# A change to a kernel

A Trainium2 kernel in Tile. Each change is traced through the code before it is run; then its result is given, and at the end why.

## The inputs

From the reference program:

~~~python
D_MODEL = 1024
BATCH = 1
SEQ = 1024
DEPTH = 1
DEC_BATCH = 8
DEC_SEQ = 1
PAST_LEN = 8192
PAGE_SIZE = 128
MIX_W = D_MODEL
POOL_W = MIX_W // 2
RWKV_W = MIX_W - POOL_W
POOL_WINDOWS = (2, 4, 8, 16)
N_POOL_GROUPS = len(POOL_WINDOWS)
POOL_GC = POOL_W // N_POOL_GROUPS
POOL_BUF = max(POOL_WINDOWS) - 1
HEAD_DIM = 64
N_HEADS = RWKV_W // HEAD_DIM
W_LORA = 64
A_LORA = 64
G_LORA = 128
SHIFT_W = 3 * RWKV_W + W_LORA + A_LORA + G_LORA
IN_W = POOL_W + SHIFT_W
D_FF = 4 * D_MODEL
RMS_EPS = 1e-6
GN_EPS = 64e-5
NORM_EPS = 1e-12
kernel_name = 'hymba_pool_rwkv7_decode_step'
_first_inputs = setup_inputs
_narrow_inputs = setup_inputs
~~~

The reference program's inputs, by name, type and shape:

~~~text
x_prompt: float32 [1, 1024, 1024]
x_sample: float32 [8, 1, 1024]
state_wkv: float32 [1, 8, 8, 64, 64]
state_shift: float32 [1, 8, 1, 1792]
state_pool: float32 [1, 8, 15, 512]
norm1_g: float32 [1, 1024]
w_in: float32 [1, 1024, 2304]
shift_mu: float32 [1, 1792]
pool_w: float32 [1, 4, 128, 128]
pool_scale: float32 [1, 512]
w0: float32 [1, 512]
w_lora_up: float32 [1, 64, 512]
a0: float32 [1, 512]
a_lora_up: float32 [1, 64, 512]
g_lora_up: float32 [1, 128, 512]
k_k: float32 [1, 512]
k_a: float32 [1, 512]
r_k: float32 [1, 8, 64]
ln_x_g: float32 [1, 512]
ln_x_b: float32 [1, 512]
w_out: float32 [1, 1024, 1024]
norm2_g: float32 [1, 1024]
w_up: float32 [1, 1024, 4096]
w_down: float32 [1, 4096, 1024]
norm_f_g: float32 [1024]
~~~

## The kernel

This version passes the check below.

~~~python
from contextlib import ExitStack
import numpy as np
import concourse.bass as bass
from concourse import mybir
F32 = mybir.dt.float32
F32R = mybir.dt.float32r
AF = mybir.ActivationFunctionType
ALU = mybir.AluOpType
AX = mybir.AxisListType
PSUM = bass.MemoryType.PSUM
DRAM = bass.MemoryType.DRAM
P = 128
D = 1024
NP = 1024
NDEC = 8
T = NP + NDEC
BLK = [(0, 512), (512, 260), (772, 260)]
SEG = [(0, 256), (256, 256), (512, 256), (768, 264)]
HALF = [(0, 512), (512, 520)]
KT = D // P
NJ = 14
BIG = 1.0e38
LEAD = 600
LEADX = 300
LEADS = 1000
LEADW = 0
LEADE = 200
LEADI = 500
LEADJ = 500
NMA = 4
NRKV = 2
NWR = 4
NWH = 6
NX = 2
QUEUE = 1
ORDER = """R0 S0 R1 S1 P00 I0 Q P01 C0 I1 P02 C1 R2 S2 R3 T S3 L I2 R4 C2 I3 R5 C3 S4 S5 I4 R6 C4 I5 R7 C5 S6 S7 I6 P10 C6 I7 P11 P12 D"""
NBV = 4
NSEG = 4
V_G1, V_MU, V_PS, V_A0, V_KK, V_KA, V_RK, V_LG, V_LB, V_G2, V_GF, V_W0 = 0, 8, 22, 26, 30, 34, 38, 42, 46, 50, 58, 66
NVEC = 70
C_ID, C_MS, C_BO, C_CJ, C_ON, C_D = 0, 128, 256, 384, 512, 640
C_RC = C_D + 520
NCONST = C_RC + 64
def shape_constants():
    c = np.zeros((P, NCONST), np.float32)
    p = np.arange(P)
    s = p % 64
    c[:, C_ID:C_ID + 128] = np.eye(P)
    t = np.arange(64)
    c[:, C_MS:C_MS + 64] = s[:, None] < t[None, :]
    c[:, C_MS + 64:C_MS + 128] = s[:, None] <= t[None, :]
    same = (p[:, None] // 64) == (p[None, :] // 64)
    c[:, C_BO:C_BO + 128] = same
    c[:, C_CJ:C_CJ + 128] = np.eye(P) - same / 64.0
    c[:, C_ON:C_ON + 128] = 1.0
    c[:, C_D:C_D + 520] = np.arange(520) % 65 > 0
    for g, w in enumerate((2, 4, 8, 16)):
        c[:, C_RC + 16 * g:C_RC + 16 * g + 16] = 1.0 / np.minimum(w, np.arange(16) + 1)
    return c
class Unit:
    def __init__(self, hp, half):
        self.hp, self.half = hp, half
        self.nm = f"{hp}_{half}"
class Block:
    def __init__(self, n):
        self.q, self.b = n // 2 % 2, n % 2 + 2 * (n // 4)
        self.nm = f"{self.q}_{self.b}"
        self.U, self.AR, self.RB, self.BKT = {}, {}, {}, {}
def build(nc, tc, I, O, dbg=None):
    with ExitStack() as ctx:
        _build(ctx, nc, tc, I, O, dbg or {})
def _build(ctx, nc, tc, I, O, dbg):
    V, A, PE, SY, GP = nc.vector, nc.scalar, nc.tensor, nc.sync, nc.gpsimd
    def f32(ap):
        return ap.bitcast(F32)
    def act(out, in_, func=AF.Copy, bias=0.0, scale=1.0, **k):
        A.activation(out, in_, func, bias=bias, scale=scale, **k)
    def open_pool(stack, name, bufs=1, **k):
        return stack.enter_context(tc.tile_pool(name=name, bufs=bufs, **k))
    R = (slice(0, 64), slice(64, 128))
    QM = (A, GP, SY)[QUEUE]
    A.preload_act_table_set("natural_log_exp_and_others")
    cp = open_pool(ctx, "const")
    wp = open_pool(ctx, "weights")
    ps_d = open_pool(ctx, "psd", 2, space=PSUM)
    ps_m = open_pool(ctx, "psm", 2, space=PSUM)
    dr = open_pool(ctx, "scratch", space=DRAM)
    mix_d = [[dr.tile([P, HALF[i][1]], F32, name=f"mix{k}_{i}") for i in range(2)] for k in range(KT)]
    cst = cp.tile([P, NCONST], F32, name="cst")
    vec = cp.tile([P, NVEC], F32, name="vec")
    SY.dma_start(vec, I["vecs"])
    ident = cst[:, C_ID:C_ID + 128]
    MS = cst[:, C_MS:C_MS + 128]
    BO = cst[:, C_BO:C_BO + 128]
    CJ = cst[:, C_CJ:C_CJ + 128]
    ON = cst[:, C_ON:C_ON + 128]
    DM = cst[:, C_D:C_D + 520]
    col = lambda base, i: vec[:, base + i:base + i + 1]
    sm = cp.tile([P, 4], F32, name="sm")
    for i, v in enumerate((1e-6, 1e-12, 64e-5, -0.5)):
        V.memset(sm[:, i:i + 1], v)
    EPS6, EPS12, EPSG, MHALF = (sm[:, i:i + 1] for i in range(4))
    ona = cp.tile([P, 26], F32, name="ona")
    omu, oka, na0, nw0 = ona[:, 0:14], ona[:, 14:18], ona[:, 18:22], ona[:, 22:26]
    V.tensor_scalar(omu, vec[:, V_MU:V_MU + 14], -1.0, 1.0, ALU.mult, ALU.add)
    V.tensor_scalar(oka, vec[:, V_KA:V_KA + 4], -1.0, 1.0, ALU.mult, ALU.add)
    V.tensor_scalar(nw0, vec[:, V_W0:V_W0 + 4], -1.0, None, ALU.mult)
    V.tensor_scalar(na0, vec[:, V_A0:V_A0 + 4], -1.0, None, ALU.mult)
    def rstd(out, ps, ms, tmp):
        act(ms, ps, AF.Identity, bias=EPS6, scale=1.0 / D)
        act(tmp, ms, AF.Ln)
        act(out, tmp, AF.Exp, scale=-0.5)
        V.tensor_tensor(tmp, out, out, op=ALU.mult)
        V.scalar_tensor_tensor(tmp, tmp, -0.5, ms, ALU.mult, ALU.mult)
        V.scalar_tensor_tensor(out, tmp, 1.5, out, ALU.add, ALU.mult)
    def sigm(out, in_, bias, scale, last_bias=0.0):
        act(out, in_, AF.Exp, bias=bias, scale=scale)
        V.tensor_scalar(out, out, BIG, None, ALU.min)
        act(out, out, AF.Ln, bias=1.0)
        act(out, out, AF.Exp, scale=-1.0, bias=last_bias)
    def weights(src, into=None):
        out = []
        n = int(np.prod(src.shape[1:]))
        for o in range(0, n, 512):
            w = min(512, n - o)
            raw = wp.tile([P, 512], F32, tag="wr", name="wr", bufs=NWR)
            if len(src.shape) > 2:
                GP.dma_start(raw.rearrange("p (m c) -> p m c", c=P), src)
            else:
                GP.dma_start(raw[:, :w], src[:, o:o + w])
            if into:
                h, l = into
            else:
                h = wp.tile([P, 512], F32R, tag="wh", name="wh", bufs=NWH)
                l = wp.tile([P, 512], F32R, tag="wl", name="wl", bufs=NWH)
            with tc.high_priority(offset=LEADW):
                act(h[:, :w], raw[:, :w])
                V.tensor_tensor(l[:, :w], raw[:, :w], f32(h[:, :w]), op=ALU.subtract)
            out += [(h[:, c:c + P], l[:, c:c + P]) for c in range(0, w, P)]
        return out
    def gemm(ps, w, ops):
        n = 3 * len(ops)
        i = 0
        for (h, l), (mh, ml) in zip(w, ops):
            for lhs, rhs in ((h, mh), (h, ml), (l, mh)):
                PE.matmul(ps, lhs, rhs, start=i == 0, stop=i == n - 1)
                i += 1
    st_left, st_x, st_s = ExitStack(), ExitStack(), ExitStack()
    zp = open_pool(st_left, "zp", reuse_waits="tile")
    rcp = open_pool(st_left, "rcp", reuse_waits="tile")
    ps_c = open_pool(st_left, "psc", 1, space=PSUM)
    pcs = ps_c.tile([P, 512], F32, name="pcs")
    ps_i = open_pool(st_left, "psi", 1, space=PSUM)
    ps_y = open_pool(st_left, "psy", 2, space=PSUM)
    s1 = open_pool(st_s, "s1", reuse_waits="tile")
    pp = open_pool(st_x, "pp", side="right", reuse_waits="tile")
    xp = open_pool(st_x, "xp", side="right", reuse_waits="tile")
    big = lambda nm, t="u0": pp.tile([P, 536], F32, tag="p" + t, name=nm)
    X = {}
    def token_block(b):
        c0, n = SEG[b]
        xh = xp.tile([P, KT, 264], F32R, tag="xh", name=f"xh{b}", bufs=NX)
        xl = xp.tile([P, KT, 264], F32R, tag="xl", name=f"xl{b}", bufs=NX)
        rs = xp.tile([P, 264], F32, tag="rs", name=f"rs{b}", bufs=NX)
        X[b] = (xh, xl, rs)
        acc = big(f"acc{b}", "f" if b % 2 else "e")[:, :512].rearrange("p (k t) -> p k t", k=2)
        raw = []
        def parts(k):
            if b == 0:
                xr = big(f"xr{b}_{k}", ("u0", "u1", "d0", "d1")[k // 2])
            elif b == 1:
                xr = s1.tile([P, 512 if k > 2 else 520], F32, tag=("w", "a", "t", "kk")[k // 2], name=f"xr{b}_{k}")
            else:
                xr = wp.tile([P, 512], F32, tag="wr", name=f"xr{b}_{k}", bufs=NWR)
            xr = xr[:, :512].rearrange("p (k t) -> p k t", k=2)
            raw.append(xr)
            SY.dma_start(xr, I["xT"][:, k:k + 2, c0:c0 + 256])
            for i in range(2):
                x, g, h = xr[:, i, :], col(V_G1, k + i), xh[:, k + i, :256]
                act(h, x, scale=g)
                V.scalar_tensor_tensor(xl[:, k + i, :256], x, g, f32(h), ALU.mult, ALU.subtract)
        def square(k):
            xr = raw[k // 2]
            if k:
                act(xr, xr, AF.Square)
                V.tensor_tensor(acc, acc, xr, op=ALU.add)
            else:
                act(acc, xr, AF.Square)
        for k in range(0, KT, 2):
            parts(k)
            if b > 1:
                square(k)
            if b == 0 and k == 2:
                yield
        yield
        if b < 2:
            for k in range(0, KT, 2):
                square(k)
        ss = (ps_i if b < 2 else ps_d).tile([P, 512], F32, tag="i" if b < 2 else "d", name=f"ss{b}")
        for i in range(2):
            PE.matmul(ss[:, :256], ON, acc[:, i, :], start=i == 0, stop=i == 1)
        if b == 3:
            xd, xg = (s1.tile([P, KT, NDEC], F32, tag=x, name=f"xd{x}") for x in ("t", "kk"))
            SY.dma_start(xd, I["xT"][:, :, NP:])
            V.tensor_tensor(xg, xd, vec[:, V_G1:V_G1 + 8].unsqueeze(2).to_broadcast([P, KT, NDEC]), op=ALU.mult)
            act(xh[:, :, 256:264], xg)
            V.tensor_tensor(xl[:, :, 256:264], xg, f32(xh[:, :, 256:264]), op=ALU.subtract)
            V.tensor_tensor(xg, xd, xd, op=ALU.mult)
            V.tensor_reduce(xd[:, 0, :], xg.rearrange("p k b -> p b k"), axis=AX.X, op=ALU.add)
            PE.matmul(ss[:, 256:264], ON, xd[:, 0, :], start=True, stop=True)
        ms, t = (s1.tile([P, 264], F32, tag="pr", name=f"{x}{b}", bufs=3) for x in ("ms", "tt"))
        with tc.high_priority(offset=LEADX if b > 1 else 0):
            rstd(rs[:, :n], ss[:, :n], ms[:, :n], t[:, :n])
        yield
    def project_block(m, w, b, use):
        n = SEG[b][1]
        first = m == 17 and b < 2
        ps = (ps_y if first else ps_d).tile([P, 512], F32, tag="y" if first else "d", name=f"pj{m}_{b}")
        gemm(ps[:, :n], w, [(X[b][0][:, k, :n], X[b][1][:, k, :n]) for k in range(KT)])
        with tc.high_priority(offset=LEADE):
            use(b, n, ps, X[b][2])
    ahead, late = {}, {}
    def project(m, half, use):
        w = ahead.pop(m, None) or weights(I["w_in"][m])
        for b in (2 * half, 2 * half + 1):
            if b in late:
                with tc.high_priority(offset=LEADX):
                    next(late.pop(b))
            project_block(m, w, b, use)
    tailU = zp.tile([P, 4, 23], F32, name="tailU")
    tailS = zp.tile([P, NJ, 9], F32, name="tailS")
    prevT = zp.tile([P, NJ, NDEC], F32, name="prevT")
    carry = zp.tile([P, NJ], F32, name="carry")
    def shifted(j, half, out):
        mu = col(V_MU, j)
        def use(b, n, ps, rs):
            l0 = 256 * (b % 2)
            pr = s1.tile([P, 264], F32, tag="pr", name=f"pr{j}_{b}", bufs=3)
            V.tensor_tensor(pr[:, :n], ps[:, :n], rs[:, :n], op=ALU.mult)
            act(out[:, l0:l0 + n], pr[:, :n], scale=omu[:, j:j + 1])
            d = out[:, l0 + 1:l0 + 256]
            V.scalar_tensor_tensor(d, pr[:, 0:255], mu, d, ALU.mult, ALU.add)
            if b:
                d = out[:, l0:l0 + 1]
                V.scalar_tensor_tensor(d, carry[:, j:j + 1], mu, d, ALU.mult, ALU.add)
            if b < 3:
                act(carry[:, j:j + 1], pr[:, 255:256])
            else:
                d = out[:, l0 + 256:l0 + 264]
                V.scalar_tensor_tensor(d, prevT[:, j, :], mu, d, ALU.mult, ALU.add)
                act(tailS[:, j, :], pr[:, 255:264])
        project(4 + j, half, use)
    wup, aup, lol = (zp.tile([P, 512], F32R, name=x) for x in ("wup", "aup", "lol"))
    glu = zp.tile([P, 512], F32, name="glu")
    Zt = {}
    def low_rank(half):
        n = HALF[half][1]
        z0 = big(f"z0{half}", "f")
        zw, za = (zp.tile([P, 520], F32R, tag=x, name=f"{x}{half}") for x in ("zw", "za"))
        z1 = zp.tile([P, 520], F32, tag="z1", name=f"z1{half}", bufs=2)
        shifted(12, half, z0)
        shifted(13, half, z1)
        sigm(z0[0:64, :n], z0[0:64, :n], 0.0, 2.0)
        V.tensor_scalar(z0[0:64, :n], z0[0:64, :n], -2.0, 1.0, ALU.mult, ALU.add)
        for z, r, q in ((zw, R[0], R[1]), (za, R[1], R[0])):
            act(z[r, :n], z0[r, :n])
            V.tensor_tensor(z[q, :n], z0[r, :n], f32(z[r, :n]), op=ALU.subtract)
        sigm(z1[:, :n], z1[:, :n], 0.0, -1.0)
        Zt[half] = (zw, za, z1)
    def lora_up(ps, w, hp, z, r, cs):
        hcol = slice(hp * P, (hp + 1) * P)
        PE.matmul(ps, w[:, hcol], z[:, cs], start=True, stop=False)
        PE.matmul(ps, lol[r, hcol], z[r, cs], start=False, stop=True)
    dvec = zp.tile([P, 4, 5, NDEC], F32, name="dvec")
    rocol = zp.tile([P, 4, NDEC], F32, name="rocol")
    def rkv(U):
        U.k, U.r, U.v = (s1.tile([P, 520], F32, tag=x, name=f"{x}{U.nm}", bufs=NRKV) for x in "krv")
        for t, base in ((U.k, 4), (U.r, 0), (U.v, 8)):
            shifted(base + U.hp, U.half, t)
    Sf = [zp.tile([P, 2, 64], F32, name=f"Sf{q}") for q in range(2)]
    blocks = [Block(n) for n in range(8)]
    def stage1(U):
        hp, nm = U.hp, U.nm
        zw, za, _ = Zt[U.half]
        r3 = lambda x: x.rearrange("p (c t) -> p c t", t=64)
        tmp = lambda x, w=512: s1.tile([P, w], F32, tag=x, name=f"{x}{nm}")
        psm = lambda x: ps_m.tile([P, 512], F32, tag="m", name=f"{x}{nm}")
        k, r, v = U.k[:, :512], U.r[:, :512], U.v[:, :512]
        if U.half:
            for q, src in ((2, U.k), (3, U.r), (4, U.v)):
                act(dvec[:, hp, q, :], src[:, 512:520])
        pw = psm("pw")
        lora_up(pw, wup, hp, zw, R[0], slice(0, 512))
        w, a = tmp("w", 520), tmp("a", 520)
        w3 = w.rearrange("p (c t) -> p c t", t=65)
        V.memset(w3[:, :, 0:1], 0.0)
        sigm(w3[:, :, 1:65], r3(pw), nw0[:, hp:hp + 1], -1.0, MHALF)
        V.tensor_tensor_scan(w, DM, w, 0.0, ALU.mult, ALU.add)
        pa = psm("pa")
        lora_up(pa, aup, hp, za, R[1], slice(0, 512))
        sigm(a[:, :512], pa, na0[:, hp:hp + 1], -1.0)
        t, kk = tmp("t"), tmp("kk")
        act(t, k, AF.Square, scale=col(V_KK, hp))
        pk = psm("pk")
        PE.matmul(pk, BO, t, start=True, stop=True)
        act(t, pk, AF.Ln, bias=EPS12)
        act(t, t, AF.Exp, scale=-0.5)
        V.scalar_tensor_tensor(kk, k, col(V_KK, hp), t, ALU.mult, ALU.mult)
        V.scalar_tensor_tensor(t, kk, -1.0, a[:, :512], ALU.mult, ALU.mult)
        act(a[:, :512], a[:, :512], AF.Identity, bias=oka[:, hp:hp + 1], scale=col(V_KA, hp))
        V.tensor_tensor(k, k, a[:, :512], op=ALU.mult)
        U.bv = rcp.tile([P, 512], F32, tag="bv", name=f"bv{nm}", bufs=NBV)
        V.scalar_tensor_tensor(U.bv, r, col(V_RK, hp), k, ALU.mult, ALU.mult)
        pb = psm("pb")
        PE.matmul(pb, BO, U.bv, start=True, stop=True)
        V.tensor_tensor(U.bv, pb, v, op=ALU.mult)
        act(a, w, AF.Exp)
        act(w, w, AF.Exp, scale=-1.0)
        Ep, Em = (x.rearrange("p (c t) -> p c t", t=65) for x in (w, a))
        for i in range(2):
            cc, ls = slice(4 * i, 4 * i + 4), slice(256 * i, 256 * i + 256)
            nm = f"{hp}_{2 * U.half + i}"
            u, pair = hp % 2, hp // 2 + 2 * U.half
            B = blocks[2 * pair + i]
            B.U[u] = U
            if u == 0:
                B.AA = rcp.tile([P, 8 * 64 + 16], F32, tag="AA", name=f"AA{B.nm}", bufs=2)
                GP.memset(B.AA[:, 512:], 0.0)
                B.gam = rcp.tile([P, 2, 4], F32, tag="gam", name=f"gam{B.nm}", bufs=4)
            act(B.gam[:, u], Ep[:, cc, 64])
            A3 = B.AA[:, 256 * u:256 * u + 256].rearrange("p (c t) -> p c t", t=64)
            seg = u + 2 * i if pair % 2 else 2 * u + i
            AR, RB, BKT = B.AR[u], B.RB[u], B.BKT[u] = ARs[seg], RBs[seg], BKTs[seg]
            for h in range(2):
                rr = R[h]
                V.tensor_tensor(AR[rr, :, 0, h, :], r3(kk[rr, ls]), Ep[rr, cc, 0:64], op=ALU.mult)
                V.tensor_tensor(AR[rr, :, 1, h, :], r3(U.r[rr, ls]), Ep[rr, cc, 1:65], op=ALU.mult)
                V.tensor_tensor(BK[rr, :, h, :], r3(t[rr, ls]), Em[rr, cc, 1:65], op=ALU.mult)
                V.tensor_tensor(BK[rr, :, 1 - h, :], r3(U.k[rr, ls]), Em[rr, cc, 1:65], op=ALU.mult)
            scs = [ps_m.tile([P, 4, 128], F32, tag="m", name=f"sc{nm}_{h}") for h in range(2)]
            for c in range(4):
                for h in range(2):
                    PE.matmul(scs[h][:, c, :], BK[R[h], c, :, :], AR[R[h], c, :, h, :], start=True, stop=True)
            for h in range(2):
                rr, ro = R[h], R[1 - h]
                psc = scs[h]
                act(A3[rr], psc[rr, :, 0:64])
                V.tensor_tensor(RB[:, :, h, :], psc[:, :, 64:128], MS[:, 64:128].unsqueeze(1).to_broadcast([P, 4, 64]),
                                op=ALU.mult)
                V.tensor_tensor(AR[ro, :, 0, h, :], psc[ro, :, 0:64], MS[ro, 0:64].unsqueeze(1).to_broadcast([64, 4, 64]),
                                op=ALU.mult)
            pt = ps_m.tile([P, 4, 128], F32, tag="m", name=f"bkt{nm}")
            for c in range(4):
                PE.transpose(pt[:, c, :], BK[:, c, :, :].rearrange("p a t -> p (a t)"), ident)
            act(BKT.rearrange("p c h t -> p c (h t)"), pt)
        if u:
            for i in range(2):
                token_rows(blocks[2 * pair + i])
    def token_rows(B):
        i = B.b % 2
        B.SV = rcp.tile([P, 4, 2, 2, 64], F32, tag="SV", name=f"SV{B.nm}", bufs=2)
        S2 = B.SV.rearrange("p (c e) u h t -> p c e u h t", e=2)
        pv = ps_m.tile([P, 2, 2, 128], F32, tag="m", name=f"vt{B.nm}")
        for u in range(2):
            for c in range(2):
                PE.transpose(pv[:, c, u, :], B.U[u].v[:, 256 * i + 128 * c:256 * i + 128 * c + 128], ident)
        for h in range(2):
            for e in range(2):
                act(S2[R[1 - h], :, e, :, h, :], pv[R[e], :, :, 64 * h:64 * h + 64])
    ARs = [rcp.tile([P, 4, 2, 2, 64], F32, name=f"AR{i}") for i in range(NSEG)]
    RBs = [rcp.tile([P, 4, 2, 64], F32, name=f"RB{i}") for i in range(NSEG)]
    BKTs = [rcp.tile([P, 4, 2, 64], F32, name=f"BKT{i}") for i in range(NSEG)]
    BK = rcp.tile([P, 4, 2, 64], F32, name="BK")
    for t in ARs:
        for h in range(2):
            GP.memset(t[R[1 - h], :, 1, h, :], 0.0)
    Xs = rcp.tile([64, 272], F32, name="Xs")
    Es = rcp.tile([64, 16, 48], F32, name="Es")
    TTs = [rcp.tile([P, 8, 2, 64], F32, name=f"TT{i}") for i in range(2)]
    blk_d = [dr.tile([32 * 2080], F32, name=f"blk{i}") for i in range(2)]
    inv_d = [dr.tile([8, 4, 32, 64], F32, name=f"inv{i}") for i in range(2)]
    parity = [0]
    def inverse_setup():
        V.memset(Xs, 0.0)
        for t in range(16):
            V.memset(Xs[:, 17 * t:17 * t + 1], 1.0)
        V.memset(Es, 0.0)
        for t in TTs:
            V.memset(t, 0.0)
        for d in inv_d:
            SY.dma_start(d[:, :, 16:32, 32:64].rearrange("c g i k -> (c g) i k"), Es[0:32, :, 0:32])
    def inverse(B):
        i2 = parity[0]
        parity[0] = 1 - i2
        blk, inv, TT = blk_d[i2], inv_d[i2], TTs[i2]
        AA = B.AA[:, 0:512].rearrange("p (c t) -> p c t", t=64)
        Dg = rcp.tile([64, 272], F32, tag="Dg", name=f"Dg{B.nm}")
        tm = rcp.tile([64, 512], F32, tag="tm", name=f"tm{B.nm}")
        tw = rcp.tile([64, 64], F32, tag="tw", name=f"tw{B.nm}")
        for h in range(2):
            SY.dma_start(blk.rearrange("(c h q) -> h q c", c=8, h=2)[h, 0:4096].rearrange("(r k) c -> r c k", k=64), AA[R[h]])
        for j in range(2):
            q = slice(16 * j, 16 * j + 16)
            SY.dma_start(Dg[32 * j:32 * j + 32, 0:256].rearrange("p (i k) -> p i k", k=16),
                         blk.rearrange("(b q) -> b q", q=2080)[:, 0:2048].rearrange("b (i k) -> b i k", k=64)[:, q, q])
        with tc.high_priority(offset=LEADI):
            m = 1
            while m < 16:
                nb = 8 // m
                def quarter(x, r, c):
                    o = 16 * m * r + m * c
                    x = x.rearrange("p (b q) -> p b q", b=nb)[:, :, o:o + 16 * m]
                    return x.rearrange("p b (i c) -> p b i c", c=16)[:, :, :, 0:m]
                L, X21 = quarter(Dg, 0, 1), quarter(Xs, 1, 0)
                if m == 1:
                    V.tensor_copy(X21, L)
                else:
                    W = tw[:, :8 * m].rearrange("p (b i j) -> p b i j", b=nb, i=m)
                    for l, r, out in ((L.rearrange("p b k i -> p b i k"), quarter(Xs, 0, 0), W),
                                      (quarter(Xs, 1, 1), W, X21)):
                        if m == 2:
                            pr = tm[:, :32].rearrange("p (k b i j) -> p k b i j", k=2, b=nb, i=2)
                            for k in range(2):
                                V.tensor_tensor(pr[:, k], l[:, :, :, k].unsqueeze(3).to_broadcast([64, nb, 2, 2]),
                                                r[:, :, k].unsqueeze(2).to_broadcast([64, nb, 2, 2]), op=ALU.mult)
                            V.tensor_tensor(out, pr[:, 0], pr[:, 1], op=ALU.add)
                            continue
                        pr = tm[:, :8 * m * m].rearrange("p (b i j k) -> p b i j k", b=nb, i=m, j=m)
                        for q in range(nb):
                            V.tensor_tensor(pr[:, q], l[:, q].unsqueeze(2).to_broadcast([64, m, m, m]),
                                            r[:, q].rearrange("p k j -> p j k").unsqueeze(1).to_broadcast([64, m, m, m]),
                                            op=ALU.mult)
                        V.tensor_reduce(out, pr, axis=AX.X, op=ALU.add)
                m *= 2
            X = Xs[:, 0:256].rearrange("p (t s) -> p t s", s=16)
            XT = X.rearrange("p t s -> p s t")
            act(Es[0:32, :, 0:16], XT[0:32])
            act(Es[32:64, :, 16:32], XT[32:64])
            act(Es[0:32, :, 32:48], X[0:32])
            act(Es[32:64, :, 32:48], XT[32:64])
            fl = lambda x: x.rearrange("c g i k -> (c g) i k")
            SY.dma_start(fl(inv[:, :, 0:16, 0:48]), Es[0:32])
            SY.dma_start(fl(inv[:, :, 16:32, 0:32]), Es[32:64, :, 0:32])
            SY.dma_start(fl(inv[:, :, 0:16, 48:64]), Es[32:64, :, 32:48])
            TX = rcp.tile([P, 8, 64], F32, tag="TX", name=f"TX{B.nm}")
            SY.dma_start(TX, inv.rearrange("c g r k -> (g r) c k"))
        with tc.high_priority(offset=LEADJ):
            pi = ps_i.tile([P, 512], F32, tag="i", name=f"pi{B.nm}")
            pz, pv = (pi[:, 128 * q:128 * q + 128].rearrange("p (c k) -> p c k", k=16) for q in range(2))
            p2 = pi[:, 256:512].rearrange("p (c k) -> p c k", k=32)
            for c in range(8):
                for g in range(4):
                    q = 64 * c + 32 * (g % 2) + 16
                    PE.matmul(pz[32 * g:32 * g + 32, c, :], B.AA[32 * g:32 * g + 16, q:q + 32],
                              TX[32 * g:32 * g + 16, c, 32:48], start=True, stop=True)
            Z = rcp.tile([P, 8, 16], F32, tag="Z", name=f"Z{B.nm}")
            act(Z, pz)
            for c in range(8):
                for g in range(4):
                    r = slice(32 * g, 32 * g + 16)
                    PE.matmul(pv[r, c, :], Z[r, c, :], TX[r, c, 48:64], start=True, stop=True)
            for g in range(4):
                r = slice(32 * g, 32 * g + 16)
                act(TX[r, :, 16:32], pv[r])
            XB = rcp.tile([P, 8, 32], F32, tag="Dg", name=f"XB{B.nm}")
            V.transpose(XB, TX[:, :, 0:32])
            Z2 = rcp.tile([P, 8, 32], F32, tag="tm", name=f"Z2{B.nm}")
            RQ = [(slice(64 * h, 64 * h + 32), slice(64 * h + 32, 64 * h + 64)) for h in range(2)]
            for c in range(8):
                for r, q in RQ:
                    PE.matmul(p2[q, c, :], AA[r, c, 32:64], XB[r, c, :], start=True, stop=True)
            for r, q in RQ:
                act(Z2[q], p2[q])
            for c in range(8):
                for r, q in RQ:
                    PE.matmul(p2[r, c, :], Z2[q, c, :], TX[q, c, 0:32], start=True, stop=True)
            for r, q in RQ:
                h = r.start // 64
                act(TT[r, :, h, 0:32], TX[r, :, 0:32])
                act(TT[q, :, h, 32:64], TX[q, :, 0:32])
                act(TT[r, :, h, 32:64], p2[r])
        B.TT = TT
    def chain(B):
        i, half = B.b % 2, B.b // 2
        SV, TT, Sq = B.SV, B.TT, Sf[B.q]
        for h in range(2):
            if B.b == 0:
                GP.memset(SV[R[h], 0, :, h, :], 0.0)
            else:
                act(SV[R[h], 0, :, h, :], Sq[R[h]])
        pyp = [ps_y.tile([P, 512], F32, tag="y", name=f"py{B.nm}_{u}") for u in range(2)]
        py = [x.rearrange("p (c h t) -> p c h t", h=2, t=64) for x in pyp]
        pq, pa = (pcs[:, o:o + 256].rearrange("p (u h t) -> p u h t", u=2, t=64) for o in (0, 256))
        pu = pa
        for c in range(4):
            gn = f"{B.nm}_{c}"
            gam = [B.gam[:, u, c:c + 1] for u in range(2)]
            sg = rcp.tile([P, 2, 2, 64], F32, tag="sg", name=f"sg{gn}", bufs=2)
            for u in range(2):
                PE.matmul(pq[:, u], B.AR[u][:, c, 0, :, :], SV[:, c, u], start=True, stop=True)
                PE.matmul(py[u][:, c, :, :], SV[:, c, u], B.AR[u][:, c, 1, :, :], start=True, stop=False)
            Q = rcp.tile([P, 2, 2, 64], F32, tag="Q", name=f"Q{gn}", bufs=1)
            act(Q, pq)
            for u in range(2):
                PE.matmul(pa[:, u], TT[:, 4 * u + c, :, :], Q[:, u], start=True, stop=True)
            for u in range(2):
                act(sg[:, u], SV[:, c, u], scale=gam[u])
            for h in range(2):
                act(SV[R[h], c, :, h, :], pa[R[h], :, h, :])
            for u in range(2):
                PE.matmul(pu[:, u], B.BKT[u][:, c, :, :], SV[:, c, u], start=True, stop=True)
            for u in range(2):
                PE.matmul(py[u][:, c, :, :], SV[:, c, u], B.RB[u][:, c, :, :], start=False, stop=True)
            for h in range(2):
                for u in range(2):
                    dst = Sq[R[h], u, :] if c == 3 else SV[R[h], c + 1, u, h, :]
                    V.scalar_tensor_tensor(dst, pu[R[h], u, h, :], gam[u][R[h]], sg[R[h], u, h, :], ALU.mult, ALU.add)
        ys, q = (rcp.tile([P, 2, 256], F32, tag=x, name=f"{x}{B.nm}") for x in ("ys", "q"))
        for u in range(2):
            for h in range(2):
                act(ys[R[h], u].rearrange("p (c t) -> p c t", t=64), py[u][R[h], :, h, :])
        fl = lambda x: x.rearrange("p u t -> p (u t)")
        pm, pv = pyp
        PE.matmul(pm, CJ, fl(ys), start=True, stop=True)
        act(fl(q), pm, AF.Square)
        PE.matmul(pv, BO, fl(q), start=True, stop=True)
        act(fl(q), pv, AF.Ln, bias=EPSG, scale=1.0 / 64)
        act(fl(q), fl(q), AF.Exp, scale=-0.5)
        V.tensor_tensor(fl(ys), pm, fl(q), op=ALU.mult)
        ts = slice(256 * i, 256 * i + 256)
        for u in range(2):
            hp = 2 * B.q + u
            PE.matmul(pm[:, 256 * u:256 * u + 256], glu[:, hp * P:(hp + 1) * P], Zt[half][2][:, ts], start=True, stop=True)
        for u in range(2):
            hp = 2 * B.q + u
            out = ys[:, u]
            V.scalar_tensor_tensor(out, out, col(V_LG, hp), B.U[u].bv[:, ts], ALU.mult, ALU.add)
            V.scalar_tensor_tensor(out, out, col(V_LB, hp), pm[:, 256 * u:256 * u + 256], ALU.add, ALU.mult)
            QM.dma_start(mix_d[4 + hp][half][:, ts], out)
            if B.b == 3:
                QM.dma_start(O["wkv_p"][hp], Sq[:, u, :])
    def decode(dp):
        zw, za, z1 = Zt[1]
        bc4 = lambda x: x.unsqueeze(2).to_broadcast([P, 4, 8])
        v4 = lambda base: bc4(vec[:, base:base + 4])
        bc = lambda x: x.unsqueeze(2).to_broadcast([P, 8, 64])
        da, dq, dk, dw, dy = (dp.tile([P, 4, 8], F32, tag=x, name=x) for x in ("da", "dq", "dk", "dw", "dy"))
        r2 = dp.tile([P, 4, 8, 2], F32, tag="r2", name="r2")
        i2 = dp.tile([P, 64], F32, tag="i2", name="i2")
        kk, b1, k, r, v = (dvec[:, :, q, :] for q in range(5))
        fl = lambda x: x.rearrange("p g b -> p (g b)")
        V.tensor_tensor(i2, ident[:, 0:64], ident[:, 64:128], op=ALU.add)
        V.memset(r2, 0.0)
        S = []
        for hp in range(4):
            S.append(dp.tile([P, 8, 64], F32, tag="S", name=f"dS{hp}", bufs=2))
            SY.dma_start(S[hp], I["state_wkvT"][:, hp])
        pt, pw = (ps_m.tile([P, 512], F32, tag="m", name=x) for x in ("pad", "pwd"))
        o4 = lambda c: pt[:, c:c + 32].rearrange("p (g b) -> p g b", b=8)
        for hp in range(4):
            lora_up(pt[:, 8 * hp:8 * hp + 8], aup, hp, za, R[1], slice(512, 520))
        for hp in range(4):
            lora_up(pw[:, 8 * hp:8 * hp + 8], wup, hp, zw, R[0], slice(512, 520))
        V.tensor_tensor(da, o4(0), v4(V_A0), op=ALU.add)
        sigm(da, da, 0.0, -1.0)
        V.tensor_tensor(dw, pw[:, 0:32].rearrange("p (g b) -> p g b", b=8), v4(V_W0), op=ALU.add)
        sigm(dw, dw, 0.0, -1.0, MHALF)
        act(dw, dw, AF.Exp, scale=-1.0)
        V.tensor_tensor(dk, k, v4(V_KK), op=ALU.mult)
        V.tensor_tensor(dq, dk, dk, op=ALU.mult)
        PE.matmul(pt[:, 64:96], BO, fl(dq), start=True, stop=True)
        act(dq, o4(64), AF.Ln, bias=EPS12)
        act(dq, dq, AF.Exp, scale=-0.5)
        V.tensor_tensor(kk, dk, dq, op=ALU.mult)
        V.tensor_tensor(b1, kk, da, op=ALU.mult)
        V.tensor_tensor(da, da, v4(V_KA), op=ALU.mult)
        V.tensor_tensor(da, da, bc4(oka), op=ALU.add)
        V.tensor_tensor(k, k, da, op=ALU.mult)
        V.tensor_tensor(dq, r, k, op=ALU.mult)
        V.tensor_tensor(dq, dq, v4(V_RK), op=ALU.mult)
        PE.matmul(pt[:, 128:160], BO, fl(dq), start=True, stop=True)
        V.tensor_tensor(rocol, o4(128), v, op=ALU.mult)
        for h in range(2):
            act(r2[R[h], :, :, h], r[R[h]])
        yield
        for hp in range(4):
            q5 = lambda q: dvec[:, hp, q, :]
            W, X2, T2 = (dp.tile([P, 8, 64], F32, tag=x, name=f"{x}{hp}") for x in ("dW", "dX", "dT"))
            pa, pv = (ps_m.tile([P, 512], F32, tag="m", name=f"{x}{hp}") for x in ("dpa", "dpv"))
            p3 = lambda x: x.rearrange("p (b v) -> p b v", v=64)
            f2 = lambda x: x.rearrange("p b v -> p (b v)")
            V.tensor_tensor(W, S[hp], bc(q5(0)), op=ALU.mult)
            PE.matmul(pa, BO, f2(W), start=True, stop=True)
            for b in range(8):
                act(X2[:, b, :], i2, scale=q5(4)[:, b:b + 1])
            PE.matmul(pv, BO, f2(X2), start=True, stop=True)
            for b in range(8):
                act(S[hp][:, b, :], S[hp][:, b, :], scale=dw[:, hp, b:b + 1])
            V.tensor_tensor(T2, p3(pa), bc(q5(1)), op=ALU.mult)
            V.tensor_tensor(S[hp], S[hp], T2, op=ALU.subtract)
            V.tensor_tensor(W, p3(pv), bc(q5(2)), op=ALU.mult)
            V.tensor_tensor(S[hp], S[hp], W, op=ALU.add)
            for b in range(8):
                PE.matmul(pa[0:64, 2 * b:2 * b + 2], S[hp][:, b, :], r2[:, hp, b, :], start=True, stop=True)
            for h in range(2):
                act(dy[R[h], hp, :], pa[0:64, 0:16].rearrange("p (b h) -> p b h", h=2)[:, :, h])
            SY.dma_start(O["wkv_s"][:, hp], S[hp])
            yield
        pt = ps_m.tile([P, 512], F32, tag="m", name="ydT")
        PE.matmul(pt[:, 64:96], CJ, fl(dy), start=True, stop=True)
        act(dq, o4(64), AF.Square)
        PE.matmul(pt[:, 128:160], BO, fl(dq), start=True, stop=True)
        for hp in range(4):
            PE.matmul(pt[:, 192 + 8 * hp:200 + 8 * hp], glu[:, hp * P:(hp + 1) * P], z1[:, 512:520],
                      start=True, stop=True)
        act(dq, o4(128), AF.Ln, bias=EPSG, scale=1.0 / 64)
        act(dq, dq, AF.Exp, scale=-0.5)
        V.tensor_tensor(da, o4(64), dq, op=ALU.mult)
        V.tensor_tensor(da, da, v4(V_LG), op=ALU.mult)
        V.tensor_tensor(da, da, rocol, op=ALU.add)
        V.tensor_tensor(da, da, v4(V_LB), op=ALU.add)
        V.tensor_tensor(da, da, o4(192), op=ALU.mult)
        for hp in range(4):
            SY.dma_start(mix_d[4 + hp][1][:, 512:520], da[:, hp, :])
    poold = zp.tile([P, 4, NDEC], F32, name="poold")
    ucar = zp.tile([P, 4, 16], F32, name="ucar")
    def pool_rows():
        sp = big("sp")
        SY.dma_start(sp[:, :480], I["state_poolT"])
        for g, win in enumerate((2, 4, 8, 16)):
            V.tensor_reduce(poold[:, g, :], sp[:, 120 * g:120 * g + 120].rearrange("p (b r) -> p b r", r=15)[:, :, 16 - win:15],
                            axis=AX.X, op=ALU.add)
        QM.dma_start(O["pool_s"], I["state_pool"][:, 1:15, :])
    def pool_group(g, half):
        win = 2 << g
        u, d = big(f"u{g}_{half}", f"u{g % 2}"), big(f"d{g}_{half}", f"d{g % 2}")
        e = d if g == 0 else big(f"e{g}_{half}", "e")
        if half:
            act(u[:, 0:16], ucar[:, g, :])
        else:
            GP.memset(u[:, 0:16], 0.0)
        def use(b, n, ps, rs):
            l0 = 16 + 256 * (b % 2)
            V.tensor_tensor(u[:, l0:l0 + n], ps[:, :n], rs[:, :n], op=ALU.mult)
        w = weights(I["w_in"][g])
        for i in range(2):
            project_block(g, w, 2 * half + i, use)
            yield
        n = HALF[half][1]
        pw_sb = pp.tile([P, P], F32, tag="pw", name=f"pw{g}_{half}")
        GP.dma_start(pw_sb, I["pool_w"][g])
        if half:
            act(tailU[:, g, :], u[:, 16 + 497:16 + 520])
        else:
            act(ucar[:, g, :], u[:, 512:528])
        src, w, i, o = u, 1, g % 2, 1
        while w < win:
            dst = (d, e)[i]
            V.tensor_tensor(dst[:, o:528], src[:, o:528], src[:, o - w:528 - w], op=ALU.add)
            src, w, i = dst, 2 * w, 1 - i
            o += w
        c = 16
        if half:
            V.tensor_tensor(poold[:, g, :], poold[:, g, :], u[:, 528:536], op=ALU.add)
            V.scalar_tensor_tensor(d[:, 528:536], poold[:, g, :], 1.0 / win, u[:, 528:536], ALU.mult, ALU.subtract)
        else:
            V.tensor_tensor(d[:, 16:32], d[:, 16:32], cst[:, C_RC + 16 * g:C_RC + 16 * g + 16], op=ALU.mult)
            V.tensor_tensor(d[:, 16:32], d[:, 16:32], u[:, 16:32], op=ALU.subtract)
            c = 32
        V.scalar_tensor_tensor(d[:, c:528], d[:, c:528], 1.0 / win, u[:, c:528], ALU.mult, ALU.subtract)
        yield
        for o, w in ((0, 256), (256, n - 256)):
            ps = ps_m.tile([P, 512], F32, tag="m", name=f"po{g}_{half}_{o}")
            PE.matmul(ps[:, :w], pw_sb, d[:, 16 + o:16 + o + w], start=True, stop=True)
            act(d[:, 16 + o:16 + o + w], ps[:, :w], scale=col(V_PS, g))
        QM.dma_start(mix_d[g][half], d[:, 16:16 + n])
    groups = {}
    def pools(half, part):
        if part == 0:
            groups[half] = [pool_group(g, half) for g in range(4)]
        for g in ((0, 1, 0, 1, 0, 1), (2, 3, 2, 3, 0, 1, 2, 3), (2, 3))[part]:
            next(groups[half][g], None)
    def tails():
        QM.dma_start(O["tailU"], tailU)
        QM.dma_start(O["tailS"], tailS)
    units = [Unit(n % 4, n // 4) for n in range(8)]
    starts = [token_block(b) for b in range(2)]
    ahead[16] = weights(I["w_in"][16, :, 0:512])
    next(starts[0])
    ahead[16] += weights(I["w_in"][16, :, 512:])
    for t in starts:
        next(t)
    ahead[17] = weights(I["w_in"][17])
    SY.dma_start(cst, I["consts"])
    for t in starts:
        next(t)
    SY.dma_start(prevT, I["state_shiftT"])
    for w, r, src in ((wup, R[0], "w_lora_up"), (aup, R[1], "a_lora_up")):
        raw = wp.tile([P, 512], F32, tag="wr", name=f"r{src}", bufs=NWR)
        for q in R:
            SY.dma_start(raw[q], I[src])
        act(w, raw)
        V.tensor_tensor(lol[r], raw[r], f32(w[r]), op=ALU.subtract)
    SY.dma_start(glu, I["g_lora_up"])
    inverse_setup()
    low_rank(0)
    def lead_chain(B):
        with tc.high_priority(offset=LEAD):
            chain(B)
    def later_tokens():
        with tc.high_priority(offset=LEADX):
            late.update((b, token_block(b)) for b in (2, 3))
            next(late[2])
            ahead[16] = weights(I["w_in"][16])
            next(late[3])
    st_d = ExitStack()
    dec = []
    def decode_start():
        st_s.close()
        dec.append(decode(open_pool(st_d, "dp", reuse_waits="tile")))
        next(dec[0])
    calls = {"R": (rkv, units), "S": (stage1, units), "I": (inverse, blocks), "C": (lead_chain, blocks)}
    for c in ORDER.split():
        if c[0] in calls:
            call, of = calls[c[0]]
            call(of[int(c[1])])
        elif c[0] == "P":
            pools(int(c[1]), int(c[2]))
        else:
            {"Q": pool_rows, "T": later_tokens, "L": lambda: low_rank(1), "D": decode_start}[c]()
    dec = dec[0]
    tails()
    st_x.close()
    x1 = []
    def open_x1(half):
        c0, n = HALF[half]
        xq = open_pool(ctx, f"x1{half}", side="right", reuse_waits="tile")
        x1.append(xq.tile([P, KT, n], F32, name=f"x1{half}"))
        for k in range(0, KT, 4):
            SY.dma_start(x1[half][:, k:k + 4, :], I["xT"][:, k:k + 4, c0:c0 + n])
    def x1s(m, c, n):
        h = int(c >= 512)
        return x1[h][:, m, c - 512 * h:c - 512 * h + n]
    def mixed(op, k, half, bufs):
        n = HALF[half][1]
        raw = op.tile([P, n], F32, tag="mr", name=f"mr{k}_{half}", bufs=bufs)
        h = op.tile([P, n], F32R, tag="mh", name=f"mh{k}_{half}", bufs=8)
        l = op.tile([P, n], F32R, tag="ml", name=f"ml{k}_{half}", bufs=8)
        SY.dma_start(raw, mix_d[k][half])
        act(h, raw)
        V.tensor_tensor(l, raw, f32(h), op=ALU.subtract)
        return h, l
    def out_block(m, w, ops, half, o, q):
        c = HALF[half][0] + o
        ps = ps_d.tile([P, 512], F32, tag="d", name=f"mx{half}_{m}_{o}_{len(ops)}")
        gemm(ps[:, :q], w, [(h[:, o:o + q], l[:, o:o + q]) for h, l in ops])
        d = x1s(m, c, q)
        V.tensor_tensor(d, ps[:, :q], d, op=ALU.add)
    lead_chain(blocks[7])
    open_x1(0)
    with tc.tile_pool(name="opa", bufs=1, side="right", reuse_waits="tile") as op:
        ops = [mixed(op, k, 0, NMA) for k in range(KT)]
        for m in range(KT):
            out_block(m, weights(I["w_out"][m]), ops, 0, 0, 512)
            next(dec, None)
    open_x1(1)
    for _ in dec:
        pass
    st_d.close()
    st_left.close()
    hq = open_pool(ctx, "h2", reuse_waits="tile")
    h2 = [hq.tile([P, KT, T], F32R, tag=f"h2{x}", name=f"h2{x}") for x in "hl"]
    rs2 = hq.tile([P, T], F32, name="rs2")
    def square_sum(ps, m, c, n, acc, sq):
        act(sq if m else acc, x1s(m, c, n), AF.Square)
        if m:
            V.tensor_tensor(acc, acc, sq, op=ALU.add)
        if m == KT - 1:
            PE.matmul(ps[:, :n], ON, acc, start=True, stop=True)
    def norm2(c, n, tmp):
        for m in range(KT):
            x, h, g = x1s(m, c, n), h2[0][:, m, c:c + n], col(V_G2, m)
            act(h, x, scale=g)
            V.scalar_tensor_tensor(h2[1][:, m, c:c + n], x, g, f32(h), ALU.mult, ALU.subtract)
        ss = ps_m.tile([P, 512], F32, tag="m", name=f"ss2{c}")
        acc = tmp(f"acc2{c}")[:, :n]
        for m in range(KT):
            square_sum(ss, m, c, n, acc, m and tmp(f"sq2_{c}_{m}")[:, :n])
        rstd(rs2[:, c:c + n], ss[:, :n], tmp(f"ms2{c}")[:, :n], tmp(f"tt2{c}")[:, :n])
    ups = {}
    def up(f, w, b):
        if f not in ups:
            ups[f] = [mp.tile([P, T], F32R, tag=f"u{x}", name=f"u{x}{f}", bufs=6) for x in "hl"]
        uh, ul = ups[f]
        c, n = BLK[b]
        cs = slice(c, c + n)
        ps = ps_u.tile([P, 512], F32, tag="u", name=f"up{f}_{c}")
        gemm(ps[:, :n], w, [(h2[0][:, k, cs], h2[1][:, k, cs]) for k in range(KT)])
        u = tmp(f"u{f}_{c}")[:, :n]
        V.scalar_tensor_tensor(u, ps[:, :n], 0.0, rs2[:, cs], ALU.max, ALU.mult)
        V.tensor_tensor(u, u, u, op=ALU.mult)
        act(uh[:, cs], u)
        V.tensor_tensor(ul[:, cs], u, f32(uh[:, cs]), op=ALU.subtract)
    ps_u = open_pool(ctx, "psu", 4, space=PSUM)
    with tc.tile_pool(name="opb", bufs=1, reuse_waits="tile") as op:
        ops = [mixed(op, k, 1, 3) for k in range(KT - 1)]
        for m in range(KT):
            w = weights(I["w_out"][m, :, :(KT - 1) * P])
            for o in (0, 260):
                out_block(m, w, ops, 1, o, 260)
        norm2(0, 512, lambda x: op.tile([P, 512], F32, tag="n2", name=x, bufs=2))
        last = [mixed(op, KT - 1, 1, 3)]
        w7 = [w for m in (0, 4) for w in weights(I["w_out"][m:m + 4, :, (KT - 1) * P:].rearrange("m p c -> p m c"))]
        for m in range(KT):
            for o in (0, 260):
                out_block(m, w7[m:m + 1], last, 1, o, 260)
    mp = open_pool(ctx, "mlp", reuse_waits="tile")
    tmp = lambda x, t="u": mp.tile([P, 512], F32, tag=t, name=x, bufs=3 if t == "u" else 1)
    w = weights(I["w_up"][0])
    up(0, w, 0)
    for c, n in BLK[1:]:
        norm2(c, n, tmp)
    for b in (1, 2):
        up(0, w, b)
    def ups_of(f):
        w = weights(I["w_up"][f])
        for b in range(3):
            up(f, w, b)
    def down(g, m, b, w):
        c, n = BLK[b]
        ps = ps_d.tile([P, 512], F32, tag="d", name=f"dn{g}_{m}_{b}")
        gemm(ps[:, :n], w, [(ups[4 * g + j][0][:, c:c + n], ups[4 * g + j][1][:, c:c + n]) for j in range(4)])
        d = x1s(m, c, n)
        V.tensor_tensor(d, ps[:, :n], d, op=ALU.add)
    for f in range(1, 4):
        ups_of(f)
    for g in range(7):
        ups_of(4 * g + 4)
        for m in range(KT):
            w = weights(I["w_down"][g, m])
            for b in range(3):
                down(g, m, b, w)
        for f in range(4 * g + 5, 4 * g + 8):
            ups_of(f)
    w7 = [hq.tile([P, 8, 512], F32R, tag=f"h2{x}", name=f"w7{x}") for x in "hl"]
    ws = [weights(I["w_down"][7, m], None if m < 4 else [x[:, m, :] for x in w7]) for m in range(KT)]
    pending = []
    def final(b, m, rs):
        c, n = BLK[b]
        h = int(b > 0)
        d = x1s(m, c, n)
        V.scalar_tensor_tensor(d, d, col(V_GF, m), rs, ALU.mult, ALU.mult)
        k = 2 if b == 2 else 4
        if m % k == k - 1:
            o = c - 512 * h
            (A if m == 3 else SY).dma_start(O["yT"][:, m + 1 - k:m + 1, c:c + n], x1[h][:, m + 1 - k:m + 1, o:o + n])
    for b, (c, n) in enumerate(BLK):
        ss = ps_u.tile([P, 512], F32, tag="u", name=f"ss3{b}")
        acc = tmp(f"acc3{c}", "acc")[:, :n]
        for m in range(KT):
            down(7, m, b, ws[m])
            d = x1s(m, c, n)
            sq = tmp(f"sq3_{b}_{m}")[:, :n] if m else acc
            act(sq, d, AF.Square)
            if 0 < m < KT - 1:
                V.tensor_tensor(acc, acc, sq, op=ALU.add)
            if m > KT - 3:
                PE.matmul(ss[:, :n], ON, acc if m < KT - 1 else sq, start=m < KT - 1, stop=m == KT - 1)
            if pending and (b == 2 or m > 2):
                final(*pending.pop(0))
        if b == 2:
            for q in pending:
                final(*q)
            pending = []
        rs = mp.tile([P, 512], F32, tag="rs3", name=f"rs3{b}", bufs=2)[:, :n]
        rstd(rs, ss[:, :n], tmp(f"ms3{b}")[:, :n], tmp(f"tt3{b}")[:, :n])
        pending += [(b, m, rs) for m in range(KT)]
    for q in pending:
        final(*q)
OUTS = {
    "yT": (P, KT, T), "wkv_p": (4, P, 64), "tailS": (P, NJ, 9), "tailU": (P, 4, 23),
    "wkv_s": (P, 4, 8, 64), "pool_s": (8, 14, 512),
}
def layout(inp):
    g = lambda n: np.asarray(inp[n])
    cols = lambda n: g(n).reshape(-1, P).T
    tiles = lambda w: w.reshape(w.shape[0] // P, P, -1, P).transpose(2, 1, 0, 3)
    A = {}
    x = np.concatenate([g("x_prompt")[0], g("x_sample")[:, 0]])
    A["xT"] = x.T.reshape(KT, P, T).transpose(1, 0, 2)
    A["consts"] = shape_constants()
    A["vecs"] = np.concatenate([cols(n) for n in ("norm1_g", "shift_mu", "pool_scale", "a0", "k_k", "k_a", "r_k",
                                                  "ln_x_g", "ln_x_b", "norm2_g", "norm_f_g", "w0")], axis=1)
    A["w_in"] = tiles(g("w_in")[0]).reshape(18, P, D)
    A["w_out"] = tiles(g("w_out")[0]).reshape(8, P, D)
    A["w_up"] = tiles(g("w_up")[0]).reshape(32, P, D)
    A["w_down"] = g("w_down")[0].reshape(8, 4, P, 8, P).transpose(0, 3, 2, 1, 4).reshape(8, 8, P, 512)
    A["state_shiftT"] = g("state_shift")[0, :, 0].reshape(NDEC, NJ, P).transpose(2, 1, 0)
    A["state_pool"] = g("state_pool")[0]
    A["state_poolT"] = A["state_pool"].reshape(120, 4, P).transpose(2, 1, 0).reshape(P, 480)
    A["state_wkvT"] = g("state_wkv")[0].reshape(NDEC, 4, 2, 64, 64).transpose(2, 4, 1, 0, 3).reshape(P, 4, NDEC, 64)
    A["w_lora_up"] = g("w_lora_up")[0]
    A["a_lora_up"] = g("a_lora_up")[0]
    A["g_lora_up"] = g("g_lora_up")[0]
    A["pool_w"] = g("pool_w")[0]
    return {k: np.ascontiguousarray(v) for k, v in A.items()}
def program(A, dbg=()):
    import concourse.bacc as bacc
    import concourse.tile as tile
    nc = bacc.Bacc("TRN2", target_bir_lowering=False, num_devices=1)
    I = {n: nc.dram_tensor(f"in_{n}", a.shape, F32, kind="ExternalInput").ap() for n, a in A.items()}
    O = {n: nc.dram_tensor(f"out_{n}", s, F32, kind="ExternalOutput").ap() for n, s in OUTS.items()}
    G = {n: nc.dram_tensor(f"dbg_{n}", s, F32, kind="ExternalOutput").ap() for n, s in dbg}
    with tile.TileContext(nc) as tc:
        build(nc, tc, I, O, G)
    return nc
def kernel(**inputs):
    from concourse.bass_utils import run_bass_kernel_spmd as run
    A = layout(inputs)
    nc = program(A)
    r = run(nc, [{f"in_{n}": a for n, a in A.items()}], core_ids=[0]).results[0]
    return outputs({n: r[f"out_{n}"] for n in OUTS})
def outputs(o):
    y = o["yT"].transpose(2, 1, 0).reshape(T, D)
    rows = lambda t: t.transpose(2, 1, 0).reshape(t.shape[2], -1)
    shift, pool = rows(o["tailS"]), rows(o["tailU"])
    return (
        y[:NP].reshape(1, NP, D), y[NP:].reshape(NDEC, 1, D),
        o["wkv_p"].reshape(1, 1, 8, 64, 64).transpose(0, 1, 2, 4, 3),
        shift[0].reshape(1, 1, 1, NJ * P), pool[:15].reshape(1, 1, 15, 512),
        o["wkv_s"].reshape(2, 64, 4, NDEC, 64).transpose(3, 2, 0, 4, 1).reshape(1, NDEC, 8, 64, 64), shift[1:].reshape(1, 8, 1, NJ * P),
        np.concatenate([o["pool_s"], pool[15:, None]], axis=1)[None],
    )
~~~

## The check

Each version is built for the chip and then run in the instruction-level simulator with its race detector on. The run must end, and the outputs must be finite and agree with the reference within bounds. A version can fail by a data race, a semaphore race, a deadlock, NaN or inf, wrong values, a read of memory that it has not written, or a refusal by the build. The simulator fills memory that was never written with NaN and refuses most reads of bytes that still belong to an earlier tile. Tile gives a tile its slot at its first write; tiles of one tag take their slots in the order in which the code first writes them, while other ready work may be reordered; a deadlock over slots is found when the kernel is built. The race detector takes semaphore waits and drains, with what follows from them, as order. Queue order serves between TensorE's matmuls and transposes, except in the row-tile case below; on another engine it does not order a compute instruction's write after an earlier compute instruction's read, whatever the distance. It also counts as data races, when nothing orders them, two engines on one PSUM bank and 32-partition quadrant, reads included; two matmuls from different row tiles of one tiling mode into one bank and quadrant; and two Pool instructions in which different Q7 cores both read or both write the same 16 partitions, the cores being counted from each operand's start partition. A wait on an engine's compute instruction covers its earlier compute instructions. Most reads of SBUF or PSUM bytes last written under another tensor's name are refused, padding included.

## Change 1, to the kernel above

~~~diff
--- before.py
+++ after.py
@@ -220,7 +220,19 @@
         with tc.high_priority(offset=LEADE):
             use(b, n, ps, X[b][2])
     ahead, late = {}, {}
+    def project_later():
+        ws = [ahead.pop(16), weights(I["w_in"][17])]
+        for b in (2, 3):
+            with tc.high_priority(offset=LEADX):
+                for _ in late.pop(b):
+                    pass
+            for w, (m, use) in zip(ws, hold):
+                project_block(m, w, b, use)
+    hold = []
     def project(m, half, use):
+        if m > 15 and half:
+            hold.append((m, use))
+            return
         w = ahead.pop(m, None) or weights(I["w_in"][m])
         for b in (2 * half, 2 * half + 1):
             if b in late:
@@ -260,6 +272,8 @@
         z1 = zp.tile([P, 520], F32, tag="z1", name=f"z1{half}", bufs=2)
         shifted(12, half, z0)
         shifted(13, half, z1)
+        if half:
+            project_later()
         sigm(z0[0:64, :n], z0[0:64, :n], 0.0, 2.0)
         V.tensor_scalar(z0[0:64, :n], z0[0:64, :n], -2.0, 1.0, ALU.mult, ALU.add)
         for z, r, q in ((zw, R[0], R[1]), (za, R[1], R[0])):
@@ -712,7 +726,6 @@
             late.update((b, token_block(b)) for b in (2, 3))
             next(late[2])
             ahead[16] = weights(I["w_in"][16])
-            next(late[3])
     st_d = ExitStack()
     dec = []
     def decode_start():
@@ -733,9 +746,11 @@
     st_x.close()
     x1 = []
     def open_x1(half):
-        c0, n = HALF[half]
+        n = HALF[half][1]
         xq = open_pool(ctx, f"x1{half}", side="right", reuse_waits="tile")
         x1.append(xq.tile([P, KT, n], F32, name=f"x1{half}"))
+    def load_x1(half):
+        c0, n = HALF[half]
         for k in range(0, KT, 4):
             SY.dma_start(x1[half][:, k:k + 4, :], I["xT"][:, k:k + 4, c0:c0 + n])
     def x1s(m, c, n):
@@ -760,6 +775,7 @@
     open_x1(0)
     with tc.tile_pool(name="opa", bufs=1, side="right", reuse_waits="tile") as op:
         ops = [mixed(op, k, 0, NMA) for k in range(KT)]
+        load_x1(0)
         for m in range(KT):
             out_block(m, weights(I["w_out"][m]), ops, 0, 0, 512)
             next(dec, None)
@@ -804,6 +820,7 @@
     ps_u = open_pool(ctx, "psu", 4, space=PSUM)
     with tc.tile_pool(name="opb", bufs=1, reuse_waits="tile") as op:
         ops = [mixed(op, k, 1, 3) for k in range(KT - 1)]
+        load_x1(1)
         for m in range(KT):
             w = weights(I["w_out"][m, :, :(KT - 1) * P])
             for o in (0, 260):
~~~

### Trace

1. The hunks in order.
   - `project_later` is new. It takes `ahead[16]` and `weights(I["w_in"][17])`, then for b = 2, 3 exhausts `late.pop(b)` and runs `project_block` for each held (m, use). It touches X[2], X[3], `wr`/`wh`/`wl`, the `d` PSUM tag, `pr`, z0 and z1.
   - `hold = []`, and `project` now stores (m, use) and returns for m > 15 with half 1.
   - `low_rank(1)` calls `project_later()` after the two `shifted` calls.
   - `later_tokens` drops `next(late[3])`, so block 3's loads, splits and squares move from T to L. These touch `xh`, `xl`, `wr` and the `acc3` tile.
   - `open_x1` keeps only the pool and the tile; `load_x1` issues the DMAs.
   - `load_x1(0)` comes after the eight `mixed` calls in `opa`.
   - `load_x1(1)` comes after the seven `mixed` calls in `opb`.

2. Names and hold contents. `hold` is bound after `project_later` is defined but before any call to it. In half 0, `m > 15 and half` is 0, so m = 16 and 17 take the old path and pop `ahead[16]` and `ahead[17]`. At T, `ahead[16] = weights(...)` fills key 16 again. At L, `shifted(12, 1, z0)` reaches `project(16, 1, use)` and `shifted(13, 1, z1)` reaches `project(17, 1, use)`. Hence `hold = [(16, use_z0), (17, use_z1)]`. Each `use` closes over its own `j`, `mu` and `out`, because each comes from its own call of `shifted`. The zip pairs weight 16 with z0 and weight 17 with z1. This closes.

3. Generators. A token block has its `parts`, a yield, then `ss` and `rstd`, and a last yield. The extra yield `if b == 0 and k == 2` is for block 0 only. At T, `next(late[2])` runs parts and squares of block 2. At L, `for _ in late.pop(2): pass` resumes at `ss2` and ends. `late.pop(3)` has not started, so its whole body, including the tile calls, runs after the projections of b = 2 have been traced. `X[3]` is set before `project_block(m, w, 3, use)`. No key or index is missing.

4. Weight slots. w16 holds two `wh` and two `wl` tiles, and w17 holds two more of each: four of `NWH = 6`. The `wr` tiles of w17 are freed once `h` and `l` are formed, and block 3's four `xr` tiles use `NWR = 4` slots, each freed after its own split, square and add. Does an `xr` slot wait on anything later? `square(k)` writes `xr` and adds it into `acc`, so each later `xr` release needs `acc` to be writable. That leads to the tile `acc3`.

5. The tag of `acc3`. The line is `acc = big(f"acc{b}", "f" if b % 2 else "e")`. For b = 3 the tag is `"pf"`, from `big = lambda nm, t="u0": pp.tile([P, 536], F32, tag="p" + t, name=nm)`. No `bufs` is passed, and `pp` comes from `open_pool(st_x, "pp", side="right", reuse_waits="tile")` with the default `bufs=1`. So `pf` has a single slot. The other users of the tag are `acc1` and `z0 = big(f"z0{half}", "f")`, that is `z00` and `z01`. Order of first writes in the old code: acc1, z00, acc3 (at T), z01 (at L). In the old code `acc3` was written ahead of `z01`, and its remaining reads, the two `PE.matmul(ss[:, :256], ON, acc[:, i, :], ...)` for b = 3, did not depend on z01. The slot could therefore pass from acc3 to z01, even though the first projection into z01 was traced earlier than those reads.

6. Order in the new code, by hand. At L, `z0` is named (no slot yet).
   - b = 2: `late.pop(2)` finishes rs2. `project_block(16, w, 2, use_z0)` runs with l0 = 0, n = 256: `act(out[:, l0:l0 + n], pr[:, :n], scale=omu[:, j:j + 1])` writes z01 columns 0 to 255. That is the first write of z01, so z01 takes the one `pf` slot, after z00 is released.
   - b = 2, m = 17: writes z1, which is in `zp` with `bufs=2`, away from this tag.
   - b = 3: the generator starts, names acc3, and its first `square(0)` does `act(acc, xr, AF.Square)`. This is the first write of acc3 and needs the `pf` slot.

7. Can z01 give the slot back before acc3 needs it? A release depends on all accessors of the tile. z01 is written again for b = 3, m = 16: `act(out[:, 256:520], pr[:, :264], ...)`. After that it is read and written by `sigm(z0[0:64, :n], ...)` and read by `act(z[r, :n], z0[r, :n])`. So z01 is live past the projection of block 3.

8. Does the block 3 projection depend on acc3? `use` begins with `V.tensor_tensor(pr[:, :n], ps[:, :n], rs[:, :n], op=ALU.mult)`, with rs = `X[3][2]`. That is written by `rstd(rs[:, :n], ss[:, :n], ...)`, and `ss` for b = 3 comes from the matmuls over `acc[:, i, :]`, i.e. acc3. So the cycle is: acc3's first write waits for z01's release; z01's release waits for its write from block 3; that write waits for `pr`, for rs3, for ss3, for acc3.

9. Could reordering break it? The block 3 generator runs under `tc.high_priority(offset=LEADX)`, which could make its instructions preferred over the projection of block 2. Tiles of one tag, however, are first written in the order in which the code writes them, and the code writes z01 first. Priority moves ready work but does not swap the two first writes. With this order and this tag a second slot would be needed, and step 5 shows that there is only one slot. The cycle is present on every schedule.

10. Remaining tags of the new order. `acc2` has tag `pe` and is finished by b = 2's `ss`. The tag `pr` has `bufs=3` and is used in order ms2, tt2, pr12_2, pr13_2, ms3, tt3, pr12_3, pr13_3, with no forward dependence among them. The two `d` slots are taken in order by ss2, pj16_2, pj17_2, ss3, pj16_3, pj17_3, each evacuated by its `use` or `rstd`. `carry` column j is written at b = 2 and read at b = 3 for the same j. These close.

11. The x1 hunks. `load_x1(0)` writes all of `x1[0]` in two DMAs before the first `out_block` of half 0, which reads `d = x1s(m, c, q)`. `load_x1(1)` comes before the first half 1 `out_block`; `norm2(0, 512, ...)` reads only x1[0]. Each `x1` pool is opened where it was before, and `opa` still nests inside that of `x1[0]`. The source is an input in DRAM. No unwritten read arises here.

12. Weighing. The x1 moves and the weight order close. The single-slot tag `pf` does not: z01 takes it in the b = 2 round and cannot release it until acc3, which needs the same slot, has been used. This is certain and is met while the build allocates slots, before any value is computed. The forecast is a deadlock over the slot of tag `pf` between z01 and acc3.

Verdict before the run: it deadlocks (chance of passing: 3 in 100).

### Result

The version deadlocked.

~~~text
DeadlockException: Deadlock detected!
Tile u2_1_5849 (needed by I-5852, InstActivation from kernel.py::77) is waiting for a slot of tag 'pu0' of pool 'pp' (bufs=1); all of that tag's slots are held by u0_1_5444.
Tile pw1_1_5586 (needed by I-5587, InstDMACopy from kernel.py::665) is waiting for a slot of tag 'pw' of pool 'pp' (bufs=1); all of that tag's slots are held by pw0_1_5579.
Tile u3_1_5891 (needed by I-5894, InstActivation from kernel.py::77) is waiting for a slot of tag 'pu1' of pool 'pp' (bufs=1); all of that tag's slots are held by u1_1_5485.
Tile acc3_2778 (needed by I-2785, InstActivation from kernel.py::77) is waiting for a slot of tag 'pf' of pool 'pp' (bufs=1); all of that tag's slots are held by z01_2686.
Tile wr_3057 (needed by I-3058, InstDMACopy from kernel.py::130) is waiting for a slot of tag 'wr' (without tag= or offset=, a tile's tag is its name) of pool 'weights' (bufs=4); all of that tag's slots are held by xr3_0_2779, xr3_2_2786, xr3_4_2794, xr3_6_2802.
Tile w1_1_3986 (needed by I-3988, InstMemset from kernel.py::310) is waiting for a slot of tag 'w' of pool 's1' (bufs=1); all of that tag's slots are held by w0_1_3879.
Tile AA1_2_5108 (needed by I-5109, InstMemset from kernel.py::342) is waiting for a slot of tag 'AA' of pool 'rcp' (bufs=2); all of that tag's slots are held by AA0_2_3912, AA0_3_3946.
If the tiles on a line above must be live at the same time, raise bufs= for their tag or give some of them another tag.
  line 937, in kernel: nc = program(A)
  line 931, in program: with tile.TileContext(nc) as tc:
~~~

## Trying a fix

Steps 5 to 8 found it: acc3_2778 waits for tag 'pf' of pool 'pp' (bufs=1), held by z01_2686. The four xr3 tiles filling 'wr' wait behind acc3. acc3 needs a slot z01 does not hold; 'pe' is free once ss2 has read acc2, and block 3 stays late.

~~~diff
--- before.py
+++ after.py
@@ -164,5 +164,5 @@
         rs = xp.tile([P, 264], F32, tag="rs", name=f"rs{b}", bufs=NX)
         X[b] = (xh, xl, rs)
-        acc = big(f"acc{b}", "f" if b % 2 else "e")[:, :512].rearrange("p (k t) -> p k t", k=2)
+        acc = big(f"acc{b}", "f" if b == 1 else "e")[:, :512].rearrange("p (k t) -> p k t", k=2)
         raw = []
         def parts(k):
~~~

Tag 'pe' now serves acc2, acc3, then the half 1 e tiles. acc2 ends at ss2, traced before acc3, and acc3 ends at ss3 without needing z01; the half 0 e tiles end at P02. z01 keeps 'pf'. No tile grows and no slot is added. The main remaining risk is a fault hidden behind the deadlock, either in the x1 loads that follow other pools' first writes or in a slot order at L. Chance of passing: 86 in 100.

The patched version passed the check.

The run confirms that giving acc3 the `"e"` slot ends the deadlock and that the moved `x1` loads pass with it; no run tested those hunks alone, and the patched version was not run on a chip. The patch cures the fault. It ties acc3's first write to acc2's release, and a half 1 e tile's to acc3's, but keeps every part of the change. The forecast's "the half 0 e tiles end at P02" is wrong: their sums end at P01, and of the `u`, `d` and `e` tiles P02 uses only `d`. Putting `next(late[3])` back at T is another place to mend, but it was not run, and it would take back the late start of block 3.

## Why change 1 failed

The check's text gives the rule: tiles of one tag are first written in code order. A slot is freed only when its tile's accesses are done, so an earlier tile must not need anything computed from a later tile of the same single slot.

The first kernel was protected by `next(late[3])` in `later_tokens`, traced before `low_rank(1)`: acc3 was written first, and the matmuls that finish it needed nothing from z01.

On a chip. The build stops while the instructions are being ordered, so no program exists and nothing reaches a chip.

The trace in hindsight. Steps 5 to 8 decided it and hold: the message names exactly that pair, tag and pool. The failing run does not test step 11's claims about the `x1` loads; the patched version keeps those loads and passed the check. Step 10's account of the `d` and `pr` slots is consistent with the message, which lists neither tag as waiting, and with the passing run, which keeps that order. Step 4 foresaw the `xr` tiles held back by acc3, seen in the `wr` line.

To carry over. When a change delays the start of a generator or merges rounds, list the first writes of every tag the change touches in the new trace order, and check that some tile holding a slot can finish without anything computed from the tile that waits for it. With one slot, as for `pf`, that means the tile just before it.
